# Re-timing the differential-attention pipeline inside the projection groups: step schedule, first head turn, head-norm and output-norm slots

A Trainium2 kernel in raw Bass, reviewed for correctness before it was run.

## The reference

~~~python
import math
import jax, jax.numpy as jnp
from jax import lax
import numpy as np
D_MODEL = 1024
BATCH = 1
SEQ = 512
DEPTH = 1
RET_HEADS = 8
RET_DK = 64
RET_DV = 128
RET_CHUNK = 128
DIFF_HEADS = 8
DIFF_DK = 64
DIFF_DV = 2 * DIFF_DK
Q_BLOCK = 128
EPS = 1e-6
RET_QK = RET_HEADS * RET_DK
RET_V = RET_HEADS * RET_DV
DIFF_QK = DIFF_HEADS * 2 * DIFF_DK
DIFF_V = DIFF_HEADS * DIFF_DV
IN_SPLITS = (RET_QK, RET_QK, RET_V, RET_V, DIFF_QK, DIFF_QK, DIFF_V, DIFF_V, D_MODEL, D_MODEL)
N_IN = 2 * RET_QK + 2 * RET_V + 2 * DIFF_QK + 2 * DIFF_V + 2 * D_MODEL
def rms_norm(x, g):
    xf = x.astype(jnp.float32)
    xf = xf * lax.rsqrt(jnp.mean(xf * xf, axis=-1, keepdims=True) + EPS)
    return xf * g.astype(jnp.float32)
def retention(q, k, v):
    B, S, H, dk = q.shape
    dv = v.shape[-1]
    C = RET_CHUNK
    n = S // C
    log_gamma = jnp.log1p(-jnp.exp2(-5.0 - jnp.arange(H, dtype=jnp.float32)))
    pos = jnp.arange(C, dtype=jnp.float32)
    rel = pos[:, None] - pos[None, :]
    inner_decay = jnp.where(rel >= 0, jnp.exp(jnp.maximum(rel, 0.0)[None] * log_gamma[:, None, None]), 0.0)
    q_decay = jnp.exp((pos + 1.0)[None] * log_gamma[:, None])
    k_decay = jnp.exp((C - 1.0 - pos)[None] * log_gamma[:, None])
    chunk_decay = jnp.exp(C * log_gamma)
    def to_chunks(t):
        return t.astype(jnp.float32).reshape(B, n, C, H, t.shape[-1]).transpose(1, 0, 3, 2, 4)
    qc = to_chunks(q)
    kc = to_chunks(k) * (dk ** -0.5)
    vc = to_chunks(v)
    def step(state, inp):
        qi, ki, vi = inp
        scores = jnp.einsum('bhnd,bhmd->bhnm', qi, ki) * inner_decay
        out = (jnp.einsum('bhnm,bhme->bhne', scores, vi)
               + jnp.einsum('bhnd,bhde->bhne', qi, state) * q_decay[..., None])
        state = (state * chunk_decay[:, None, None]
                 + jnp.einsum('bhmd,bhme->bhde', ki * k_decay[..., None], vi))
        return state, out
    state0 = jnp.zeros((B, H, dk, dv), jnp.float32)
    _, out = lax.scan(step, state0, (qc, kc, vc))
    return out.transpose(1, 0, 3, 2, 4).reshape(B, S, H, dv)
def diff_attention(q, k, v, lam):
    B, S, H, _, dk = q.shape
    slopes = jnp.exp2(-8.0 * jnp.arange(1, H + 1, dtype=jnp.float32) / H)
    q = q.astype(jnp.float32) * (dk ** -0.5)
    k = k.astype(jnp.float32)
    v = v.astype(jnp.float32)
    outs = []
    for i in range(S // Q_BLOCK):
        start, end = i * Q_BLOCK, (i + 1) * Q_BLOCK
        qb = q[:, start:end]
        kb = k[:, :end]
        vb = v[:, :end]
        dist = (jnp.arange(start, end)[:, None] - jnp.arange(end)[None, :]).astype(jnp.float32)
        s = jnp.einsum('bqhjd,bkhjd->bhjqk', qb, kb) - slopes[None, :, None, None, None] * dist
        s = jnp.where(dist >= 0, s, -jnp.inf)
        p = jax.nn.softmax(s, axis=-1)
        a = p[:, :, 0] - lam * p[:, :, 1]
        outs.append(jnp.einsum('bhqk,bkhe->bqhe', a, vb))
    return jnp.concatenate(outs, axis=1)
def first_inputs(seed: int = 0) -> dict:
    key = jax.random.key(seed)
    ks = jax.random.split(key, 15)
    f32 = jnp.float32
    n = lambda k, s: jax.random.normal(k, s, f32)
    return {
        "x": n(ks[0], (BATCH, SEQ, D_MODEL)),
        "norm_g": 1.0 + 0.02 * n(ks[1], (DEPTH, D_MODEL)),
        "w_in": n(ks[2], (DEPTH, D_MODEL, N_IN)) * D_MODEL ** -0.5,
        "ret_norm_g": 1.0 + 0.02 * n(ks[3], (DEPTH, RET_V)),
        "ret_w_o": n(ks[4], (DEPTH, RET_V, D_MODEL)) * RET_V ** -0.5,
        "diff_q_norm_g": 1.0 + 0.02 * n(ks[5], (DEPTH, DIFF_DK)),
        "diff_k_norm_g": 1.0 + 0.02 * n(ks[6], (DEPTH, DIFF_DK)),
        "diff_lq1": 0.1 * n(ks[7], (DEPTH, DIFF_DK)),
        "diff_lk1": 0.1 * n(ks[8], (DEPTH, DIFF_DK)),
        "diff_lq2": 0.1 * n(ks[9], (DEPTH, DIFF_DK)),
        "diff_lk2": 0.1 * n(ks[10], (DEPTH, DIFF_DK)),
        "diff_sub_norm_g": 1.0 + 0.02 * n(ks[11], (DEPTH, DIFF_V)),
        "diff_w_o": n(ks[12], (DEPTH, DIFF_V, D_MODEL)) * DIFF_V ** -0.5,
        "w_out": n(ks[13], (DEPTH, D_MODEL, D_MODEL)) * D_MODEL ** -0.5,
    }
def first_block(x, norm_g, w_in, ret_norm_g, ret_w_o, diff_q_norm_g, diff_k_norm_g,
              diff_lq1, diff_lk1, diff_lq2, diff_lk2, diff_sub_norm_g, diff_w_o, w_out):
    B, S, _ = x.shape
    split_idx = [int(v) for v in np.cumsum(IN_SPLITS)[:-1]]
    for l in range(DEPTH):
        h = rms_norm(x, norm_g[l]).astype(x.dtype)
        z = jnp.einsum('bsd,dn->bsn', h, w_in[l])
        (q_r, k_r, v_r, gate_r, q_d, k_d, v_d, gate_d,
         mg_r, mg_d) = jnp.split(z, split_idx, axis=-1)
        o_r = retention(q_r.reshape(B, S, RET_HEADS, RET_DK),
                        k_r.reshape(B, S, RET_HEADS, RET_DK),
                        v_r.reshape(B, S, RET_HEADS, RET_DV))
        o_r = rms_norm(o_r, ret_norm_g[l].reshape(RET_HEADS, RET_DV)).reshape(B, S, RET_V)
        o_r = (o_r * jax.nn.silu(gate_r.astype(jnp.float32))).astype(x.dtype)
        y_r = jnp.einsum('bse,ed->bsd', o_r, ret_w_o[l])
        lam_init = 0.8 - 0.6 * math.exp(-0.3 * l)
        lam = (jnp.exp(jnp.sum(diff_lq1[l].astype(jnp.float32) * diff_lk1[l].astype(jnp.float32)))
               - jnp.exp(jnp.sum(diff_lq2[l].astype(jnp.float32) * diff_lk2[l].astype(jnp.float32)))
               + lam_init)
        qd = rms_norm(q_d.reshape(B, S, DIFF_HEADS, 2, DIFF_DK), diff_q_norm_g[l])
        kd = rms_norm(k_d.reshape(B, S, DIFF_HEADS, 2, DIFF_DK), diff_k_norm_g[l])
        o_d = diff_attention(qd, kd, v_d.reshape(B, S, DIFF_HEADS, DIFF_DV), lam)
        o_d = rms_norm(o_d, diff_sub_norm_g[l].reshape(DIFF_HEADS, DIFF_DV)) * (1.0 - lam_init)
        o_d = (o_d.reshape(B, S, DIFF_V) * jax.nn.silu(gate_d.astype(jnp.float32))).astype(x.dtype)
        y_d = jnp.einsum('bse,ed->bsd', o_d, diff_w_o[l])
        m = jax.nn.sigmoid(mg_r) * y_r + jax.nn.sigmoid(mg_d) * y_d
        x = (x + jnp.einsum('bsd,de->bse', m, w_out[l])).astype(x.dtype)
    return x
D_MIX = D_MODEL
A_HEAD_DIM = 64
A_HEADS = (D_MIX // 2) // A_HEAD_DIM
A_WIDTH = A_HEADS * A_HEAD_DIM
DILATED_PATTERNS = ((128, 1), (512, 4), (2048, 16))
BLOCK = 128
B_HEADS = 8
QK_NOPE_DIM = 64
QK_ROPE_DIM = 32
V_HEAD_DIM = (D_MIX - A_WIDTH) // B_HEADS
B_WIDTH = B_HEADS * V_HEAD_DIM
Q_LORA_RANK = 256
KV_LORA_RANK = 128
ROPE_THETA = 10000.0
REL_BUCKETS = 32
REL_MAX_DISTANCE = 2048
IN_SPLITS_2 = (A_WIDTH, A_WIDTH, A_WIDTH, A_WIDTH,
             Q_LORA_RANK, KV_LORA_RANK, QK_ROPE_DIM, B_WIDTH)
IN_COLS = sum(IN_SPLITS_2)
def rmsnorm(t, gain):
    tf = t.astype(jnp.float32)
    return tf * lax.rsqrt(jnp.mean(tf * tf, axis=-1, keepdims=True) + EPS) * gain.astype(jnp.float32)
def rope(t, cos, sin):
    t1, t2 = jnp.split(t, 2, axis=-1)
    return jnp.concatenate([t1 * cos - t2 * sin, t1 * sin + t2 * cos], axis=-1)
def t5_bucket(dist):
    max_exact = REL_BUCKETS // 2
    d = jnp.maximum(dist.astype(jnp.float32), 1.0)
    large = max_exact + (jnp.log(d / max_exact) / math.log(REL_MAX_DISTANCE / max_exact)
                         * (REL_BUCKETS - max_exact)).astype(jnp.int32)
    large = jnp.minimum(large, REL_BUCKETS - 1)
    return jnp.where(dist < max_exact, dist, large)
def dilated_pattern(q, k, v, rel_bias, window, dilation):
    B, S, H, D = q.shape
    steps = window // dilation
    span = dilation * BLOCK
    Sp = -(-S // span) * span
    nb = Sp // span
    pad = ((0, 0), (0, Sp - S), (0, 0), (0, 0))
    def blocks(t):
        return jnp.pad(t, pad).reshape(B, nb, BLOCK, dilation, H, D)
    def with_prev(t):
        prev = jnp.pad(t[:, :-1], ((0, 0), (1, 0), (0, 0), (0, 0), (0, 0), (0, 0)))
        return jnp.concatenate([prev, t], axis=2)
    qb = blocks(q)
    kw = with_prev(blocks(k))
    vw = with_prev(blocks(v))
    qi = jnp.arange(BLOCK)[:, None]
    ki = jnp.arange(2 * BLOCK)[None, :]
    j = qi + BLOCK - ki
    bias = rel_bias[t5_bucket(jnp.maximum(j, 0) * dilation)]
    bias = jnp.transpose(bias, (2, 0, 1)).astype(jnp.float32)
    valid = ((j >= 0) & (j <= steps))[None] & \
        ((jnp.arange(nb)[:, None, None] > 0) | (ki >= BLOCK)[None])
    s = jnp.einsum('bnqrhd,bnkrhd->bnrhqk', qb, kw) * (A_HEAD_DIM ** -0.5) + bias
    s = jnp.where(valid[None, :, None, None], s, -jnp.inf)
    m = jnp.max(s, axis=-1, keepdims=True)
    p = jnp.exp(s - m)
    den = jnp.sum(p, axis=-1)
    den_q = jnp.transpose(den, (0, 1, 4, 2, 3))
    o = jnp.einsum('bnrhqk,bnkrhd->bnqrhd', p, vw) / den_q[..., None]
    o = o.reshape(B, Sp, H, D)[:, :S]
    m = jnp.transpose(m[..., 0], (0, 1, 4, 2, 3)).reshape(B, Sp, H)[:, :S]
    den = den_q.reshape(B, Sp, H)[:, :S]
    return o, m, den
def dilated_window_attention(q, k, v, rel_bias):
    outs, log_dens = [], []
    for window, dilation in DILATED_PATTERNS:
        o, m, den = dilated_pattern(q, k, v, rel_bias, window, dilation)
        outs.append(o)
        log_dens.append(m + jnp.log(den))
    alpha = jax.nn.softmax(jnp.stack(log_dens, axis=0), axis=0)
    return jnp.sum(alpha[..., None] * jnp.stack(outs, axis=0), axis=0)
def latent_attention(c_q, c_kv, k_rope_in, positions, q_c_gain, w_uq, kv_c_gain, w_ukv,
                     qn_gain, qr_gain, kn_gain, kr_gain):
    B, S, _ = c_q.shape
    q = jnp.matmul(rmsnorm(c_q, q_c_gain), w_uq.astype(jnp.float32))
    q = q.reshape(B, S, B_HEADS, QK_NOPE_DIM + QK_ROPE_DIM)
    kv = jnp.matmul(rmsnorm(c_kv, kv_c_gain), w_ukv.astype(jnp.float32))
    kv = kv.reshape(B, S, B_HEADS, QK_NOPE_DIM + V_HEAD_DIM)
    q_nope = rmsnorm(q[..., :QK_NOPE_DIM], qn_gain)
    q_rope = rmsnorm(q[..., QK_NOPE_DIM:], qr_gain)
    k_nope = rmsnorm(kv[..., :QK_NOPE_DIM], kn_gain)
    v = kv[..., QK_NOPE_DIM:]
    k_rope = rmsnorm(k_rope_in, kr_gain)
    inv_freq = ROPE_THETA ** (-jnp.arange(0, QK_ROPE_DIM, 2, dtype=jnp.float32) / QK_ROPE_DIM)
    ang = positions.astype(jnp.float32)[..., None] * inv_freq
    cos, sin = jnp.cos(ang), jnp.sin(ang)
    q_rope = rope(q_rope, cos[:, :, None], sin[:, :, None])
    k_rope = rope(k_rope, cos, sin)
    scale = (QK_NOPE_DIM + QK_ROPE_DIM) ** -0.5
    nb = S // BLOCK
    qn_b = q_nope.reshape(B, nb, BLOCK, B_HEADS, QK_NOPE_DIM).transpose(1, 0, 2, 3, 4)
    qr_b = q_rope.reshape(B, nb, BLOCK, B_HEADS, QK_ROPE_DIM).transpose(1, 0, 2, 3, 4)
    kpos = jnp.arange(S)
    def one_block(args):
        qn, qr, i = args
        s = (jnp.einsum('bqhd,bkhd->bhqk', qn, k_nope)
             + jnp.einsum('bqhd,bkd->bhqk', qr, k_rope)) * scale
        qpos = i * BLOCK + jnp.arange(BLOCK)
        s = jnp.where((qpos[:, None] >= kpos[None, :])[None, None], s, -jnp.inf)
        p = jax.nn.softmax(s, axis=-1)
        return jnp.einsum('bhqk,bkhd->bqhd', p, v)
    o = lax.map(one_block, (qn_b, qr_b, jnp.arange(nb)))
    return o.transpose(1, 0, 2, 3, 4).reshape(B, S, B_WIDTH)
def hybrid_layer(x, positions, rel_bias, norm_gain, w_in, a_q_gain, a_k_gain, q_c_gain, w_uq,
                 kv_c_gain, w_ukv, qn_gain, qr_gain, kn_gain, kr_gain, w_out):
    B, S, _ = x.shape
    h = rmsnorm(x, norm_gain)
    proj = jnp.matmul(h, w_in.astype(jnp.float32))
    idx = np.cumsum(IN_SPLITS_2)[:-1].tolist()
    q_a, k_a, v_a, z_a, c_q, c_kv, k_rope, z_b = jnp.split(proj, idx, axis=-1)
    q_a = rmsnorm(q_a.reshape(B, S, A_HEADS, A_HEAD_DIM), a_q_gain)
    k_a = rmsnorm(k_a.reshape(B, S, A_HEADS, A_HEAD_DIM), a_k_gain)
    v_a = v_a.reshape(B, S, A_HEADS, A_HEAD_DIM)
    o_a = dilated_window_attention(q_a, k_a, v_a, rel_bias).reshape(B, S, A_WIDTH)
    o_b = latent_attention(c_q, c_kv, k_rope, positions, q_c_gain, w_uq, kv_c_gain, w_ukv,
                           qn_gain, qr_gain, kn_gain, kr_gain)
    mixed = jnp.concatenate([o_a * jax.nn.silu(z_a), o_b * jax.nn.silu(z_b)], axis=-1)
    out = jnp.matmul(mixed, w_out.astype(jnp.float32))
    return (x.astype(jnp.float32) + out).astype(x.dtype)
def second_inputs(seed: int = 0) -> dict:
    key = jax.random.key(seed)
    ks = jax.random.split(key, 18)
    f32 = jnp.float32
    def nrm(k, shape, scale):
        return jax.random.normal(k, shape, f32) * scale
    def gain(k, shape):
        return 1.0 + 0.05 * jax.random.normal(k, shape, f32)
    x = jax.random.normal(ks[0], (BATCH, SEQ, D_MODEL), f32)
    offsets = jax.random.randint(ks[1], (BATCH, 1), 0, 1024, dtype=jnp.int32)
    positions = (jnp.arange(SEQ, dtype=jnp.int32)[None, :] + offsets).astype(jnp.int32)
    return {
        "x": x,
        "positions": positions,
        "rel_bias": nrm(ks[2], (REL_BUCKETS, A_HEADS), 0.1),
        "norm_gain": gain(ks[3], (DEPTH, D_MODEL)),
        "w_in": nrm(ks[4], (DEPTH, D_MODEL, IN_COLS), D_MODEL ** -0.5),
        "a_q_gain": gain(ks[5], (DEPTH, A_HEAD_DIM)),
        "a_k_gain": gain(ks[6], (DEPTH, A_HEAD_DIM)),
        "q_c_gain": gain(ks[7], (DEPTH, Q_LORA_RANK)),
        "w_uq": nrm(ks[8], (DEPTH, Q_LORA_RANK, B_HEADS * (QK_NOPE_DIM + QK_ROPE_DIM)), Q_LORA_RANK ** -0.5),
        "kv_c_gain": gain(ks[9], (DEPTH, KV_LORA_RANK)),
        "w_ukv": nrm(ks[10], (DEPTH, KV_LORA_RANK, B_HEADS * (QK_NOPE_DIM + V_HEAD_DIM)), KV_LORA_RANK ** -0.5),
        "qn_gain": gain(ks[11], (DEPTH, QK_NOPE_DIM)),
        "qr_gain": gain(ks[12], (DEPTH, QK_ROPE_DIM)),
        "kn_gain": gain(ks[13], (DEPTH, QK_NOPE_DIM)),
        "kr_gain": gain(ks[14], (DEPTH, QK_ROPE_DIM)),
        "w_out": nrm(ks[15], (DEPTH, D_MIX, D_MODEL), D_MIX ** -0.5),
    }
def second_block(x, positions, rel_bias, norm_gain, w_in, a_q_gain, a_k_gain, q_c_gain, w_uq,
              kv_c_gain, w_ukv, qn_gain, qr_gain, kn_gain, kr_gain, w_out):
    for l in range(DEPTH):
        x = hybrid_layer(x, positions, rel_bias, norm_gain[l], w_in[l], a_q_gain[l], a_k_gain[l],
                         q_c_gain[l], w_uq[l], kv_c_gain[l], w_ukv[l], qn_gain[l], qr_gain[l],
                         kn_gain[l], kr_gain[l], w_out[l])
    return x
def setup_inputs(seed=0):
    out = dict(first_inputs(seed))
    for name, value in second_inputs(seed + 1).items():
        if name != "x":
            out[name + "_2"] = value
    return out
def reference(
    x, norm_g, w_in, ret_norm_g, ret_w_o, diff_q_norm_g, diff_k_norm_g, diff_lq1, diff_lk1,
    diff_lq2, diff_lk2, diff_sub_norm_g, diff_w_o, w_out, positions_2, rel_bias_2, norm_gain_2,
    w_in_2, a_q_gain_2, a_k_gain_2, q_c_gain_2, w_uq_2, kv_c_gain_2, w_ukv_2, qn_gain_2,
    qr_gain_2, kn_gain_2, kr_gain_2, w_out_2,
):
    x = first_block(
        x, norm_g, w_in, ret_norm_g, ret_w_o, diff_q_norm_g, diff_k_norm_g, diff_lq1, diff_lk1,
        diff_lq2, diff_lk2, diff_sub_norm_g, diff_w_o, w_out,
    )
    return second_block(
        x, positions_2, rel_bias_2, norm_gain_2, w_in_2, a_q_gain_2, a_k_gain_2, q_c_gain_2,
        w_uq_2, kv_c_gain_2, w_ukv_2, qn_gain_2, qr_gain_2, kn_gain_2, kr_gain_2, w_out_2,
    )
_drawn_inputs = setup_inputs
def setup_inputs(seed=0):
    import zlib
    import numpy as np
    out = dict(_drawn_inputs(seed))
    spreads = {}
    factors = {'norm_g': 3.206,
     'ret_norm_g': 8.0,
     'diff_q_norm_g': 8.0,
     'diff_k_norm_g': 8.0,
     'diff_lq1': 200.0,
     'diff_lk1': 53.648,
     'diff_lq2': 8.0,
     'diff_lk2': 8.0,
     'diff_sub_norm_g': 8.0,
     'rel_bias_2': 8.0,
     'norm_gain_2': 6.105,
     'a_q_gain_2': 8.0,
     'a_k_gain_2': 8.0,
     'q_c_gain_2': 8.0,
     'kv_c_gain_2': 8.0,
     'qn_gain_2': 8.0,
     'qr_gain_2': 8.0,
     'kn_gain_2': 8.0,
     'kr_gain_2': 8.0}
    for name, (base, spread) in spreads.items():
        noise = np.random.default_rng([zlib.crc32(name.encode()), seed]).standard_normal(out[name].shape)
        drawn = base * np.exp(spread * noise) if base else spread * noise
        out[name] = __import__('jax').numpy.asarray(drawn.astype(out[name].dtype))
    for name, factor in factors.items():
        out[name] = (out[name] * factor).astype(out[name].dtype)
    return out
~~~

## The kernel before

This version passed the check below.

Parts that the change does not touch are left out, as marked.

~~~python
from contextlib import ExitStack
import math
import numpy as np
import concourse.bass as bass
from concourse import mybir
F32 = mybir.dt.float32
F32R = mybir.dt.float32r
I32 = mybir.dt.int32
ALU = mybir.AluOpType
ACT = mybir.ActivationFunctionType
AX = mybir.AxisListType
P = 128
S = 512
D = 1024
TT = S // P
KD = D // P
EPS = 1e-6
MASKED = -1.0e30
RH, RDK, RDV = 8, 64, 128
H, DK, DV = 8, 64, 128
N_IN = 9216
A_W = 512
QL, KVL, ROPE, NOPE = 256, 128, 32, 64
IN2 = 4 * A_W + QL + KVL + ROPE + A_W
LAM_INIT = 0.8 - 0.6
MLA_K = NOPE + ROPE
RAW_SLOTS, CHUNK = 2, 2
SPLIT_SLOTS = 4
NCOL = 44
TOP = 3.0e38
Z_CQ, Z_KCAT, Z_QLAT = 1536, 1536, 2304
RSQRT_MAGIC = 1597463007.0
ROUND_MAGIC = 1.5 * 2.0 ** 23
TWO_PI_PARTS = (6.28125, 0.00193023681640625, 5.0663948059082e-06, 9.8371e-10)
# ... lines 35 to 37 left out
    g += [("w_in", 512 * i, 512, KD, "copy", 512 * i) for i in range(1, 4)]
    g += [("w_in", 7168 + 512 * i, 512, KD, "tanhT", 512 * i) for i in range(2)]
    g += [("w_in", 2048 + 512 * i, 512, KD, "gate", 512 * i) for i in range(2)]
    g += [("ret_w_o", 512 * i, 512, KD, "mixT", 512 * i) for i in range(2)]
    for what, pair in (("qk", 0), ("vg", 0), ("qk", 1), ("vg", 1), ("qk", 2), ("qk", 3), ("vg", 2), ("vg", 3)):
        c0, c1 = (3072, 4096) if what == "qk" else (5120, 6144)
        g += [("w_in", (c0 + 256 * pair, c1 + 256 * pair), 512, KD, what, pair)]
    g += [("w_in", 8192 + 512 * i, 512, KD, "tanhT", 512 * i) for i in range(2)]
    g += [("diff_w_o", 512 * i, 512, KD, "mixaddT", 512 * i) for i in range(2)]
    g += [("w_out", 512 * i, 512, KD, "residualT", 512 * i) for i in range(2)]
    g += [("w_in_2", 2048, 416, KD, "copy", Z_CQ)]
    g += [("w_in_2", 512 * i, 512, KD, "copy", 512 * i) for i in range(2)]
    g += [("w_uq_2", 384 * i, 384, QL // P, "copy", Z_QLAT + 384 * i) for i in range(2)]
    g += [("w_in_2", 1024, 512, KD, "copy", 1024)]
    g += [("w_ukv_2", 512 * i, 512, KVL // P, "copykv", 512 * i) for i in range(2)]
    g += [("w_in_2", 1536, 512, KD, "gateT", 0), ("w_in_2", 2464, 512, KD, "gateT", 512)]
    g += [("w_out_2", 512 * i, 512, KD, "residualT", 512 * i) for i in range(2)]
    return g
GROUPS = plan()
NG = len(GROUPS)
NK = [g[3] for g in GROUPS]
SLAB0 = [sum(NK[:i]) for i in range(NG)]
GROUP_OF = [g for g in range(NG) for _ in range(NK[g])]
CHUNKS = [(g, k, min(CHUNK, NK[g] - k)) for g in range(NG) for k in range(0, NK[g], CHUNK)]
CHUNK_OF = [c for c, (_, _, n) in enumerate(CHUNKS) for _ in range(n)]
CHUNK_START = [SLAB0[g] + k for g, k, _ in CHUNKS]
BY_ACT = [g[4] in ("copy", "copykv", "queryT", "qk", "vg") for g in GROUPS]
BY_DVE = [g[4] == "vg" or not act for g, act in zip(GROUPS, BY_ACT)]
DMAS = [len(GROUPS[g][1]) if GROUPS[g][4] in ("qk", "vg") else 1 for g, _, _ in CHUNKS]
RAW_DUE = [16 * sum(DMAS[c % RAW_SLOTS:c + 1:RAW_SLOTS]) for c in range(len(CHUNKS))]
BY_COLUMN = [g[4].endswith("T") for g in GROUPS]
TANHS = [g for g in range(NG) if GROUPS[g][4] == "tanhT"]
G_RET_OUT, G_DIFF_OUT, G_OUT, G_LAYER2, G_UQ, G_UKV, G_OUT2 = 8, 20, 22, 24, 27, 30, 34
G_ROW, G_LAM, G_RET0, G_RET, G_LAT, G_CT, G_VALUES, G_GATES = 1, 2, 3, 4, 24, 26, 29, 32
G_QD, G_DIFF, G_DIFF0, G_DIFF1 = 10, 11, 11, 19
G_QK, G_VG = (10, 12, 14, 15), (11, 13, 16, 17)
HEAD_NORM = {10: 0, 12: 1, 14: 2, 15: 3, 25: 0, 26: 512}
TURNED = {G_RET_OUT: 8, G_DIFF_OUT: 16}
TURN0 = {g: KD * i for i, g in enumerate(TURNED)}
TURN_LAT = KD * len(TURNED)
XT_DMA = [0, 1, 2, 2, 3, 3, 4, 4]
WARM = 4
DIFF_STEPS = ((42, 0), (94, 11), (158, 31), (198, 49), (272, 86))
def diff_due(v):
    for (v0, n0), (v1, n1) in zip(DIFF_STEPS, DIFF_STEPS[1:]):
        if v < v1:
            return max(0, n0 + (n1 - n0) * (v - v0 + 1) // (v1 - v0))
    return DIFF_STEPS[-1][1]
def turn_count(w, i):
    return 2 * w + 2 - i
HEAD_SUMS = {4: 0, 7: 1, 9: 2, 11: 3}
NORM_STEPS = range(12, 28, 2)
OUT_NORM_STEPS = range(8, 24, 2)
def keys_spread_at(w):
    v = next(v for v in range(300) if diff_due(v) >= 10 * (w - 1) + 4) if w else TT * KD
    return 2 * math.ceil((v / TT + 5.6) / 2)
KEYS_SPREAD = {keys_spread_at(w): w for w in range(H)}
RET_SLAB = SLAB0[G_RET0]
RET_STEPS = 4 * (RH // 2 + 1)
def ret_step_of(s):
    n = s - RET_SLAB
    return divmod(n, 4) if 0 <= n < RET_STEPS else (None, None)
def in_diff(g):
    return G_DIFF0 <= g <= G_DIFF1
HEAD_STEPS = 3 * (4 * H + 2) + 1
HEADS_FIRST = 23
def heads_slot_of(g, k):
    return TT * (SLAB0[g] + k - SLAB0[G_VALUES])
def heads_due(v):
    return max(0, min(HEAD_STEPS, v - HEADS_FIRST + 1))
def since_gates(g, k, t):
    e = heads_slot_of(g, k) + t
    for gg in (G_GATES, G_GATES + 1):
        end = heads_slot_of(gg, KD)
        if -TT <= e - end <= TT:
            return gg, e - end
    return None, None
def in_heads(g):
    return G_VALUES <= g <= G_OUT2
def in_steps(g):
    return in_diff(g) or in_heads(g)
def turn_at(n):
    p, c = divmod(n + 5, 4)
    if not 1 <= p < H:
        return None
    if p < H // 2:
        return (p, c - 2) if c >= 2 else None
    return p, c
def turn_number(p, c):
    return 2 * p + c if p < H // 2 else H + 4 * (p - H // 2) + c
QUERY_SUMS = {2 * i + 8: i for i in range(8)}
KEY_SUMS = {41 + i: 8 + i for i in range(4)}
LATENT_PIECES = (23, 25, 27, 29, 31, *range(45, 57))
ROTATIONS = {32 + i: i for i in range(14)}
GATE_TANH, GATE_LAST = {-2: 0, -1: 1, 1: 2, 2: 3}, {0: 0, 1: 1, 3: 2, 4: 3}
GATE_STEP = {19: 0, 20: 1, 21: 2, 22: 3, 29: 4, 30: 5, 31: 6}
SPLIT_STEP = {20: 0, 21: 1, 22: 2, 28: 3, 30: 4, 31: 5, 32: 6, 34: 7}
def normed_in(g):
    return in_diff(g) and g - 1 in HEAD_NORM
NORMED_INPUT = [g[0] in ("w_in", "w_in_2") for g in GROUPS]
def shape_constants():
# ... lines 139 to 159 left out
    small = np.concatenate([k_decay, q_decay, chunk_cols, np.tile(inv_freq[None], (P, 1))], 1).astype(f)
    return {
# ... lines 162 to 165 left out
        "c_logc": np.tile(logc[None], (H, 1)).astype(f),
    }
def build(nc, a):
    with ExitStack() as ctx:
        def sb(name, shape, dt, scope=ctx):
            return scope.enter_context(nc.sbuf_tensor(name, shape, dt))
        def sem(name):
            return ctx.enter_context(nc.semaphore(name))
# ... lines 174 to 253 left out
        bias_dram = nc.dram_tensor("bias_dram", [H, 640], F32)
        rms_dram = nc.dram_tensor("rms_dram", [2, S], F32)
        Z = [ctx.enter_context(nc.psum_tensor(f"Z{i}", [P, 512], F32)) for i in range(4)]
        A = [ctx.enter_context(nc.psum_tensor(f"A{i}", [P, 512], F32)) for i in range(4)]
# ... lines 258 to 307 left out
        LAG = 2
# ... lines 309 to 326 left out
        LATENT_SQUARES = [("q", i) for i in range(2 * TT)] + [("k", t) for t in range(TT)]
# ... lines 328 to 374 left out
        def _(sp):
# ... lines 376 to 392 left out
            def keys_spread(w):
# ... lines 394 to 396 left out
                for j in range(2):
                    for half in halves:
                        sp.dma_start(k_stack[half, stack_slot(w, j), :, :].bitcast(F32), keys_once[halves[j], :, :].bitcast(F32)).then_inc(k_in, 16)
            x_turned(0, 1)
            first_slab(0)
# ... lines 402 to 422 left out
            for c in range(5, len(CHUNKS)):
                g, k, n = CHUNKS[c]
                if g == G_LAM and k == 6:
                    sp.wait_ge(row_ready, 1)
                    sp.dma_start(bias_dram[:, :], bias_row).then_inc(row_out, 16)
                    sp.wait_ge(row_out, 16)
                if SLAB0[g] + k - SLAB0[G_DIFF0] in KEYS_SPREAD:
                    keys_spread(KEYS_SPREAD[SLAB0[g] + k - SLAB0[G_DIFF0]])
                if g == G_DIFF_OUT + 1 and k == 0:
                    sp.wait_ge(p_t, 4 * H)
# ... lines 433 to 459 left out
        def _(act):
# ... lines 461 to 472 left out
            def take(g, t):
# ... lines 474 to 495 left out
                elif kind == "vg":
# ... lines 497 to 502 left out
                    else:
                        act.wait_ge(z_by_dve, dve_evacs[G_VG[arg - 1]] + t + 3)
                    act.activation(tmp[:, t % 2, 0:256], Z[t][:, 256:512], ACT.Tanh,
                                   scale=rms[:, 0, 1, t:t + 1]).then_inc(gd_tanh, 1)
# ... lines 507 to 561 left out
            def latent_square(q):
# ... lines 563 to 572 left out
                else:
                    t, half = divmod(i, 2)
                    src = z_sb[:, t, Z_QLAT + 384 * half:Z_QLAT + 384 * (half + 1)]
                    dst = tmp[:, q % 2, 0:384]
                act.activation(dst, src, ACT.Square).then_inc(lat_square, 1)
# ... lines 578 to 590 left out
            def diff_queries(w):
# ... lines 592 to 596 left out
                if w >= 2:
                    act.wait_ge(s_mm, 8 * (w - 1))
                for j, half in enumerate(halves):
                    act.copy(q_stack[half, stack_slot(w, j), :], q_once[half, :]).then_inc(q_hi, 1)
            def diff_keys(w):
                act.wait_ge(qk_t, turn_count(w, 1))
# ... lines 603 to 609 left out
            def diff():
                N = 4 * H
# ... lines 612 to 637 left out
            def heads():
                N = 4 * H
# ... lines 640 to 658 left out
                    act.activation(probs[:, n % 4, j, 0:w], probs[:, n % 4, j, 0:w], ACT.Exp, bias=nmax[:, j, n:n + 1],
                                   scale=-1.0, accum_out=rsum[:, n, j:j + 1]).then_inc(h_exp, 1)
                for n in range(N + 2):
                    if n >= 5 and n % 4 == 1 and n < N:
                        pair_row(n // 4 - 1)
                    if n < N:
                        exps(n, 0)
                        exps(n, 1)
                    if n >= 4 and n % 4 == 0:
                        pair_spread(n // 4 - 1)
                    yield
                    if turn_at(n):
                        heads_turned(*turn_at(n))
                    yield
                    if n == N:
                        pair_row(H - 1)
                    split(n)
                    yield
                split(N + 2)
                yield
            def heads_slot(g, k, steps):
                v = heads_slot_of(g, k)
                hi(SLAB0[g] + k + 3)
                if g == G_VALUES and k == 5:
                    heads_turned(0, 0)
                    heads_turned(0, 1)
                if g == G_VALUES and 2 <= k < 6:
                    latent_square(2 * k - 4)
                    latent_square(2 * k - 3)
                for t in range(TT):
                    if g == G_GATES and k == 0:
                        latent_square(2 * TT + t)
                    for _ in range(heads_due(v + t) - heads_due(v + t - 1)):
                        next(steps)
                    gg, e = since_gates(g, k, t)
                    if e in GATE_TANH:
                        take(gg, GATE_TANH[e])
                    if k == NK[g] - 1 and GROUPS[g][4] != "gateT":
                        take(g, t)
            def diff_slot(g, k, steps):
                s, v = SLAB0[g] + k, TT * (KD * (g - G_DIFF0) + k)
                hi(s + 3)
                if g == G_DIFF0 and k == KD - 1:
                    diff_keys(0)
                    diff_queries(0)
                if g + 1 in TURNED and k >= 4:
                    turned(oT_hi[:, k - 4, :], turn_gain(g + 1, k - 4))
                for t in range(TT):
                    for _ in range(diff_due(v + t) - diff_due(v + t - 1)):
                        next(steps)
                    if g - 1 in TANHS and t == 2 and 1 <= k <= TT:
                        mix_row(g - 1, k - 1)
                    if k == KD - 1:
                        take(g, t)
            act.dma_start(cols_in[:, :], a["cols"]).then_inc(g_loaded, 16)
            act.wait_ge(warm, 1)
            act.activation(tmp[:, 1, 0:1], tmp[:, 0, 0:1], ACT.Copy, scale=1.0)
            act.wait_ge(g_loaded, 16)
            x_high(0)
            for k in range(SPLIT_SLOTS):
                hi(k)
                if k:
                    x_high(k)
            for k in range(SPLIT_SLOTS, KD):
                x_high(k)
            act.wait_ge(cols_ready, 1)
            act.activation(cols[:, 35:36], cols_in[:, 35:36], ACT.Copy, scale=DK ** -0.5)
            steps, head_steps = diff(), heads()
            for g in range(NG + 1):
                n = NK[g] if g < NG else 0
                for k in range(0 if g in (0, G_RET_OUT) or in_steps(g - 1) else min(n, 2)):
                    hi(SLAB0[g] + k)
                    retention(SLAB0[g] + k - 3)
                    if g - 1 in TURNED and k == 0:
                        turned(oT_hi[:, KD - 1, :], turn_gain(g - 1, KD - 1))
                if g - 1 == G_ROW:
                    rms_written(0)
                if g and not in_steps(g - 1):
                    retention((SLAB0[g] if g < NG else 0) - 1)
                    for t in range(TT):
                        take(g - 1, t)
                    if n > 2:
                        hi(SLAB0[g] + 2)
                    if g - 1 == G_LAM:
                        act.wait_ge(lam_dots, 1)
                        act.activation(lam[:, 2:4], lam[:, 0:2], ACT.Exp).then_inc(lam_exps, 1)
                if in_diff(g):
                    for k in range(KD):
                        diff_slot(g, k, steps)
# ... lines 748 to 794 left out
        def _(pool):
# ... lines 796 to 840 left out
            def latent_queries(step):
# ... lines 842 to 844 left out
                rope = q4[:, :, :, NOPE:MLA_K]
                half = ROPE // 2
                t1, t2 = rope[:, :, :, 0:half], rope[:, :, :, half:ROPE]
                a1, a2 = (gateT[:, i, :].rearrange("p (t h f) -> p t h f", t=TT, h=H) for i in range(2))
                (sin1, sin2), (cos1, cos2) = ([v.unsqueeze(2).broadcast_to([P, TT, H, half]) for v in vs]
                                              for vs in (sin_q, cos_q))
                t = step % TT
# ... lines 852 to 872 left out
            def diff():
                N = 4 * H
# ... lines 875 to 887 left out
            def heads():
                N = 4 * H
                def gate(n):
                    if n in GATE_STEP:
                        p = GATE_STEP[n]
                        pool.wait_ge(pair_out, p + 1)
                        pool.wait_ge(th_used, 8 + p + 1)
                        pool.tensor_tensor(o_raw(p), o_raw(p), gateT[:, p, :],
                                           ALU.mult).then_inc(pair_gated, 1)
                def row_gated(p):
                    pool.wait_ge(row_evicted, p + 1)
                    pool.wait_ge(th_used, 8 + p + 1)
                    pool.tensor_tensor(o_raw(p), o_raw(p), gateT[:, p, :], ALU.mult).then_inc(pair_first, 1)
                def low(n):
                    if n in SPLIT_STEP:
                        p = SPLIT_STEP[n]
                        hi_, lo_ = pair_split(p)
                        pool.wait_ge(pair_hi, p + 1)
                        pool.tensor_tensor(lo_, o_raw(p), hi_, ALU.subtract).then_inc(pair_lo, 1)
                for n in range(N + 2):
                    low(n - 1)
                    if n == N + 1:
                        row_gated(H - 1)
                    yield
                    yield
                    gate(n)
                    yield
                low(N + 2)
                yield
            def heads_slot(g, k, steps):
                v = heads_slot_of(g, k)
                lo(SLAB0[g] + k + 3)
                for t in range(TT):
                    for _ in range(heads_due(v + t) - heads_due(v + t - 1)):
                        next(steps)
                    if v + t in ROTATIONS:
                        latent_queries(ROTATIONS[v + t])
            def diff_slot(g, k, steps):
                v = TT * (KD * (g - G_DIFF0) + k)
                lo(SLAB0[g] + k + 3)
                if g == G_DIFF0 and k == 1:
                    diff_bias(0)
                for half in range(2):
                    if normed_in(g) and k < 2:
                        t = 2 * k + half
                        pool.wait_ge(z_by_act, act_evacs[g - 1] + t + 1)
                        square(normed(g - 1, t), 512, squares_d)
                    for _ in range(diff_due(v + 2 * half + 1) - diff_due(v + 2 * half - 1)):
                        next(steps)
            steps, head_steps = diff(), heads()
            for g in range(NG + 1):
                n = NK[g] if g < NG else 0
                for k in range(0 if g and in_steps(g - 1) else min(n, 3)):
                    lo(SLAB0[g] + k)
                    retention(SLAB0[g] + k - 3)
                    key_square(SLAB0[g] + k - SLAB0[G_UQ] - 1)
                if in_diff(g):
                    for k in range(KD):
                        diff_slot(g, k, steps)
                    continue
                if in_heads(g):
                    for k in range(NK[g]):
                        heads_slot(g, k, head_steps)
                    continue
                for k in range(3, n):
                    lo(SLAB0[g] + k)
                    retention(SLAB0[g] + k - 3)
                    if g and g - 1 in HEAD_NORM and k < 7:
                        t = k - 3
                        pool.wait_ge(z_by_act, act_evacs[g - 1] + t + 1)
                        square(normed(g - 1, t), 512, squares_2)
        @block.vector
        def _(dve):
            chain = [0]
            def link(ins):
                ins.then_inc(dve_chain, 1)
                chain[0] += 1
                dve.wait_ge(dve_chain, chain[0])
            count = {"t": 0, "sq": 0, "th": 0}
            def rsqrt(n, parts=range(4), c0=0):
                v, y, w = rs_a[:, c0:c0 + n], rstd[:, c0:c0 + n], rs_b[:, c0:c0 + n]
                for part in parts:
                    if part == 0:
                        link(dve.tensor_scalar(w.bitcast(I32), v.bitcast(I32), 1, None, ALU.logical_shift_right))
                        link(dve.tensor_scalar(y.bitcast(I32), w.bitcast(I32), -1.0, RSQRT_MAGIC, ALU.mult, ALU.add))
                    else:
                        link(dve.tensor_tensor(w, y, y, ALU.mult))
# ... lines 975 to 1117 left out
            def gate_last(g, t):
# ... lines 1119 to 1121 left out
                dve.scalar_tensor_tensor(gt, tmp[:, t % 2, :], 1.0, gt, ALU.add, ALU.mult).then_inc(th_used, 1)
            def diff_heads_normed(half):
                n = H // 2 * (half + 1)
                dve.wait_ge(o_squared, TT * n)
                dve.wait_ge(o_out, n)
# ... lines 1127 to 1135 left out
                for t in range(TT):
                    yield
                    o = o_sb[:, t, 512 * half:512 * half + 512].rearrange("p (h e) -> p h e", h=H // 2)
                    r = rstd[:, 4 * t:4 * t + 4].unsqueeze(2).broadcast_to([P, H // 2, DV])
                    dve.tensor_tensor(o, o, r, ALU.mult).then_inc(o_normed, 1)
                yield
            def retention():
# ... lines 1143 to 1164 left out
                def head_sums(p):
                    for hh in range(2):
                        sum_squares(stat[:, 0:32].rearrange("p (t h) -> p t h", t=TT)[:, :, 2 * p + hh],
                                    bias[:, hh, :].rearrange("p (t e) -> p t e", t=TT))
                def heads_normed(half):
                    dve.wait_ge(sq_used, count["sq"])
                    n = RH // 2
                    link(dve.tensor_scalar(rs_a[:, 0:16].rearrange("p (t h) -> p t h", t=TT),
                                           stat[:, 0:32].rearrange("p (t h) -> p t h", t=TT)[:, :, n * half:n * (half + 1)],
                                           1.0 / DV, EPS, ALU.mult, ALU.add))
                    rsqrt(16)
                    for t in range(TT):
                        o = o_sb[:, t, 512 * half:512 * half + 512].rearrange("p (h e) -> p h e", h=n)
                        r = rstd[:, n * t:n * (t + 1)].unsqueeze(2).broadcast_to([P, n, DV])
                        dve.tensor_tensor(o, o, r, ALU.mult).then_inc(o_normed, 1)
# ... lines 1180 to 1193 left out
            def diff():
                N = 4 * H
                for n in range(N + 4):
# ... lines 1197 to 1210 left out
                                                     nmax[:, j, n:n + 1]).then_inc(s_max, 1)
                    if i == 1 and h + 1 < H:
                        keys_low(h + 1)
                    if 0 <= n - LAG < N:
                        m = n - LAG
                        wm = P * (m % 4 + 1)
                        dve.wait_ge(p_t, m + 1)
                        if m >= 2:
                            dve.wait_ge(o_mm, m - 1)
                        dve.tensor_copy(pT[:, 0, m % 2, 0:wm], A[2][:, 0:wm]).then_inc(p_out, 1)
                    if i == 3 and n >= 7:
                        hd = h - 1
                        dve.wait_ge(o_squared, TT * (hd + 1))
                        if hd % 2 == 0:
                            dve.wait_ge(z_by_dve, dve_evacs[G_VG[hd // 2] + 1])
                        o = o_sb[:, :, DV * hd:DV * (hd + 1)]
                        dve.tensor_tensor(o, A[3][:, :].rearrange("p (t e) -> p t e", t=TT), o,
                                          ALU.mult).then_inc(o_out, 1)
                    if 1 <= n < N + 1:
                        m = n - 1
                        wm = P * (m % 4 + 1)
                        dve.wait_ge(s_scaled, m + 1)
                        p0 = diff_probs(0, m, wm)
                        dve.scalar_tensor_tensor(p0, p0, rinv[:, m, 0:1], diff_probs(1, m, wm), ALU.mult,
                                                 ALU.add).then_inc(s_comb, 1)
                    if i == 2 and h + 1 < H:
                        queries_low(h + 1)
                    yield
                    if i in (0, 1) and h + 1 < H:
                        yield
                    yield
            def queries_low(w):
                for j, half in enumerate(halves):
                    dve.wait_ge(q_hi, 2 * w + j + 1)
                    slot = stack_slot(w, j)
                    dve.tensor_tensor(q_stack[halves[1 - j], slot, :], q_once[half, :], q_stack[half, slot, :],
                                      ALU.subtract).then_inc(q_lo, 1)
            def keys_low(w):
                dve.wait_ge(k_hi, w + 1)
                dve.tensor_tensor(keys_once[:, 1, :], k_once[:, :], keys_once[:, 0, :], ALU.subtract).then_inc(k_lo, 1)
            def diff_slot(g, k, steps, norms):
                v = TT * (KD * (g - G_DIFF0) + k)
                if g == G_DIFF0 + 1 and k == 0:
                    keys_low(0)
                    queries_low(0)
                for t in range(TT):
                    if normed_in(g) and TT * k + t in HEAD_SUMS:
                        head_sums(HEAD_SUMS[TT * k + t], squares_d)
                    for _ in range(diff_due(v + t) - diff_due(v + t - 1)):
                        next(steps)
                    if normed_in(g) and TT * k + t in NORM_STEPS:
                        next(norms[g])
                    if g == G_VG[3] and TT * k + t in OUT_NORM_STEPS:
                        next(norms["first"])
                    if g == G_DIFF1 and k in (5, 6):
                        next(norms["second"])
                    if k == KD - 1:
                        take(g, t)
                if g + 1 in TURNED and k >= 4:
                    turned(oT_lo[:, k - 4, :], oT_hi[:, k - 4, :], turn_gain(g + 1, k - 4))
            def heads():
                N = 4 * H
                def scores(n, j):
                    p, i = divmod(n, 4)
                    w = P * (i + 1)
                    slot = 2 * (p % 2) + j
                    if i == 0 and p < H // 2:
                        dve.wait_ge(dil_in[slot], 16 * (p // 2 + 1))
                    if n == 4 * (H // 2) and j == 0:
                        dve.wait_ge(causal_in, 16)
                    b = head_bias(slot)[:, w - 1::-1] if p < H // 2 else dist[:, S - w:S]
                    if n >= 4:
                        dve.wait_ge(h_pt, 2 * (n - 4) + j + 1)
                    dve.wait_ge(h_mm, 2 * (max(n, 4 * p + 1) if p < H // 2 else n) + j + 1)
                    dve.tensor_tensor_reduce(probs[:, n % 4, j, 0:w], A[j][:, score_columns(i, p < H // 2)], b, -1.0, TOP,
                                             ALU.add, ALU.min, nmax[:, j, n:n + 1]).then_inc(h_max, 1)
                def turned_probs(m, j):
                    p, i = divmod(m, 4)
                    used = p - 1 if i == 0 else p
                    dve.wait_ge(h_pt, 2 * m + j + 1)
                    if used > 0:
                        dve.wait_ge(h_o, used)
                    dve.tensor_copy(turned_place(m, j),
                                    A[2][:, 0:P * (i + 1)].rearrange("p (b s) -> p b s", s=P)).then_inc(h_pt_out, 1)
                def pair_end(p):
                    if p == H - 1:
                        dve.wait_ge(pair_first, 1)
                    dve.wait_ge(h_o, p + 1 if p < H - 1 else H + 1)
                    dve.scalar_tensor_tensor(o_raw(p), A[3][:, :], 0.5, o_raw(p), ALU.mult, ALU.mult).then_inc(pair_out, 1)
                scores(0, 0)
                scores(0, 1)
                for n in range(N + 2):
                    if 0 <= n - 2 < N:
                        turned_probs(n - 2, 1)
                    if n >= 6 and n % 4 == 2 and n < N:
# ... lines 1306 to 1320 left out
            def heads_slot(g, k, steps, norms):
                v = heads_slot_of(g, k)
                for t in range(TT):
# ... lines 1324 to 1326 left out
                    for _ in range(heads_due(v + t) - heads_due(v + t - 1)):
                        next(steps)
                    if v + t in LATENT_PIECES:
                        next(norms)
                    if k == NK[g] - 1:
                        if GROUPS[g][4] == "gateT":
# ... lines 1333 to 1338 left out
            def rotate(view, heads, cos, sin, scr):
                half = ROPE // 2
                t1, t2 = view[:, :, :, 0:half], view[:, :, :, half:ROPE]
                n = TT * heads * half
                a1, a2 = (scr[:, i, 0:n].rearrange("p (t h f) -> p t h f", t=TT, h=heads) for i in range(2))
                c = cos.unsqueeze(2).broadcast_to([P, TT, heads, half])
                s_ = sin.unsqueeze(2).broadcast_to([P, TT, heads, half])
                link(dve.tensor_tensor(a1, t1, s_, ALU.mult))
                link(dve.tensor_tensor(a2, t2, s_, ALU.mult))
# ... lines 1348 to 1429 left out
            for g in range(NG):
                if in_diff(g):
                    for k in range(KD):
                        diff_slot(g, k, steps, norms)
# ... lines 1434 to 1474 left out
                if g == G_RET0:
# ... lines 1476 to 1478 left out
                    dve.wait_ge(row_out, 16)
                    next(ret_steps)
                if g in (G_RET, G_RET + 1):
                    next(ret_steps)
                if g == G_LAT:
                    latent_start()
                if g in HEAD_NORM and not in_diff(g + 1):
                    head_norm(g, squares_2, g + 1 == G_CT)
        @block.tensor
        def _(pe):
# ... lines 1489 to 1573 left out
            def diff():
                N = 4 * H
# ... lines 1576 to 1589 left out
                def outputs(m):
# ... lines 1591 to 1594 left out
                    if im == 0 and hm % 2 == 0:
                        pe.wait_ge(z_by_act, act_evacs[G_VG[hm // 2] + 1])
                    for kb in range(im + 1):
                        kk = slice(P * kb, P * (kb + 1))
# ... lines 1599 to 1630 left out
            def heads_turn(p, c):
# ... lines 1632 to 1638 left out
                K = P if p < H // 2 else MLA_K
# ... lines 1640 to 1644 left out
            def heads():
                N = 4 * H
# ... lines 1647 to 1719 left out
            def turn_when_ready(g, k):
                half = k // 4
                if k % 4 == 0:
                    if g == G_RET_OUT:
                        pe.wait_ge(r_xe, RH)
                        pe.wait_ge(th_used, 4 * (half + 1))
                    else:
                        pe.wait_ge(o_normed, 4 * (half + 3))
                if g == G_DIFF_OUT and k == 3:
                    pe.wait_ge(o_out, H)
                turn(o_sb, k)
            def project(g):
                _, _, width, nk, kind, _ = GROUPS[g]
                if G_RET_OUT <= g < G_RET_OUT + 2 or G_DIFF_OUT <= g < G_DIFF_OUT + 2:
                    a_hi, a_lo, k0 = oT_hi, oT_lo, 0
                elif G_UQ <= g < G_UQ + 2 or G_UKV <= g < G_UKV + 2:
                    a_hi, a_lo, k0 = cT_hi, cT_lo, 0 if g < G_UKV else 2
                else:
                    a_hi, a_lo, k0 = hT_hi, hT_lo, 0
                if g == 0:
                    pe.wait_ge(x_hi, 1)
                    pe.wait_ge(hi_ready, 1)
                    for t in range(TT):
                        pe.matmul(Z[t][:, :], w_hi[:, 0, P * t:P * (t + 1)], hT_hi[:, 0, :], start=True, stop=False)
                    pe.wait_ge(x_lo, 1)
                    for t in range(TT):
                        pe.matmul(Z[t][:, :], w_hi[:, 0, P * t:P * (t + 1)], hT_lo[:, 0, :], start=False, stop=False)
                    pe.wait_ge(lo_ready, 1)
                    for t in range(TT):
                        last = pe.matmul(Z[t][:, :], w_lo[:, 0, P * t:P * (t + 1)], hT_hi[:, 0, :], start=False, stop=False)
                    last.then_inc(slab_used, 1)
                for k in range(0 if g else 1, nk):
                    s = SLAB0[g] + k
                    if g == 0:
                        pe.wait_ge(x_lo, k + 1)
                    if g in TURNED:
                        pe.wait_ge(t_lo, TURN0[g] + k + 1)
                    if g == G_OUT:
                        pe.wait_ge(m_low, k + 1)
                    if g == G_LAYER2:
                        pe.wait_ge(x2_low, k + 1)
                    if g == G_OUT2:
                        pe.wait_ge(pair_lo, k + 1)
                    if g >= G_OUT2:
                        a_hi, a_lo = (cT_hi, cT_lo) if k < 3 else (hT_hi, hT_lo)
                    if k == KD - 1 and g == G_DIFF0:
                        diff_turn(0, 1)
                        diff_turn(0, 0)
                    if k == 5 and g == G_VALUES:
                        pe.wait_ge(head_normed, 24)
                        heads_turn(0, 0)
                        heads_turn(0, 1)
                    if g + 1 in TURNED and k >= 4:
                        turn_when_ready(g + 1, k - 4)
                    sl = s % SPLIT_SLOTS
                    pe.wait_ge(lo_ready, s + 1)
                    for t in range(TT):
                        if k == 0 and g:
                            z_freed(pe, g - 1, t)
                        tt = slice(P * t, P * (t + 1))
                        if BY_COLUMN[g]:
                            r_hi, r_lo = mixed(k) if G_OUT <= g < G_OUT + 2 else (a_hi[:, k, :], a_lo[:, k, :])
                            last = mm3(Z[t][:, :], w_hi[:, sl, tt], w_lo[:, sl, tt], r_hi, r_lo, k == 0, k == nk - 1)
                        else:
                            last = mm3(Z[t][:, 0:width], a_hi[:, k0 + k, tt], a_lo[:, k0 + k, tt],
                                       w_hi[:, sl, 0:width], w_lo[:, sl, 0:width], k == 0, k == nk - 1)
                        if k == nk - 1:
                            last.then_inc(z_ready, 1)
                        elif t == TT - 1:
                            last.then_inc(slab_used, 1)
                        if t == 1:
                            retention(s)
                        if in_diff(g):
                            v = TT * (KD * (g - G_DIFF0) + k) + t
                            for _ in range(diff_due(v) - diff_due(v - 1)):
                                next(steps)
                        if in_heads(g):
                            v = heads_slot_of(g, k) + t
                            for _ in range(heads_due(v) - heads_due(v - 1)):
                                next(head_steps)
                    if g in TURNED and 2 <= k < 6:
                        turn_when_ready(g, k + 2)
                    if g == G_LAYER2 and k == 7:
                        pe.wait_ge(x2_sum, 1)
                        pe.wait_ge(t_lo, TURN_LAT)
                        for t in range(TT):
                            last = pe.matmul(A[3][:, t:t + 1], gateT[:, 0, P * t:P * (t + 1)], cols[:, 41:42],
                                             start=True, stop=True)
# ... lines 1808 to 1826 left out
def kernel(**inputs):
# ... lines 1828 to 1849 left out
    args = {n: nc.dram_tensor(f"in_{n}", v.shape, mybir.dt.from_np(v.dtype), kind="ExternalInput").ap()
            for n, v in arrays.items()}
    args["out"] = nc.dram_tensor("out", (D, S), F32, kind="ExternalOutput").ap()
# ... lines 1853 to 1856 left out
~~~

## The change

The differential-attention steps are interleaved with projection matmuls at slots counted by `v`. This version starts the steps later, reshapes their rate over groups 11 to 19, and moves the first head's turn from the end of group 11 to the third slab of group 12. The Pool squares, DVE head sums and norm steps are spread more evenly over their group, and the first output norm is stretched from group 17 into group 18. The aim is to keep the PE from waiting on DVE, ACT and Pool.

~~~diff
--- before.py
+++ after.py
@@ -76,21 +76,23 @@
 TURN0 = {g: KD * i for i, g in enumerate(TURNED)}
 TURN_LAT = KD * len(TURNED)
 XT_DMA = [0, 1, 2, 2, 3, 3, 4, 4]
 WARM = 4
-DIFF_STEPS = ((42, 0), (94, 11), (158, 31), (198, 49), (272, 86))
+DIFF_STEPS = ((52, 0), (98, 11), (158, 31), (184, 45), (198, 49), (222, 61), (228, 62), (272, 86))
 def diff_due(v):
     for (v0, n0), (v1, n1) in zip(DIFF_STEPS, DIFF_STEPS[1:]):
         if v < v1:
             return max(0, n0 + (n1 - n0) * (v - v0 + 1) // (v1 - v0))
     return DIFF_STEPS[-1][1]
 def turn_count(w, i):
     return 2 * w + 2 - i
-HEAD_SUMS = {4: 0, 7: 1, 9: 2, 11: 3}
-NORM_STEPS = range(12, 28, 2)
-OUT_NORM_STEPS = range(8, 24, 2)
+HEAD_SUMS = {5: 0, 8: 1, 11: 2, 14: 3}
+NORM_STEPS = range(15, 31, 2)
+OUT_NORM_STEPS = range(10, 42, 4)
+FIRST_TURN = TT * KD + 8
+SQUARES_AT = {1: 0, 2: 1, 4: 2, 6: 3}
 def keys_spread_at(w):
-    v = next(v for v in range(300) if diff_due(v) >= 10 * (w - 1) + 4) if w else TT * KD
+    v = next(v for v in range(300) if diff_due(v) >= 10 * (w - 1) + 4) if w else FIRST_TURN + TT
     return 2 * math.ceil((v / TT + 5.6) / 2)
 KEYS_SPREAD = {keys_spread_at(w): w for w in range(H)}
 RET_SLAB = SLAB0[G_RET0]
 RET_STEPS = 4 * (RH // 2 + 1)
@@ -697,9 +699,9 @@
                         take(g, t)
             def diff_slot(g, k, steps):
                 s, v = SLAB0[g] + k, TT * (KD * (g - G_DIFF0) + k)
                 hi(s + 3)
-                if g == G_DIFF0 and k == KD - 1:
+                if v == FIRST_TURN:
                     diff_keys(0)
                     diff_queries(0)
                 if g + 1 in TURNED and k >= 4:
                     turned(oT_hi[:, k - 4, :], turn_gain(g + 1, k - 4))
@@ -927,10 +929,10 @@
                 lo(SLAB0[g] + k + 3)
                 if g == G_DIFF0 and k == 1:
                     diff_bias(0)
                 for half in range(2):
-                    if normed_in(g) and k < 2:
-                        t = 2 * k + half
+                    if normed_in(g) and 2 * k + half in SQUARES_AT:
+                        t = SQUARES_AT[2 * k + half]
                         pool.wait_ge(z_by_act, act_evacs[g - 1] + t + 1)
                         square(normed(g - 1, t), 512, squares_d)
                     for _ in range(diff_due(v + 2 * half + 1) - diff_due(v + 2 * half - 1)):
                         next(steps)
@@ -1249,9 +1251,9 @@
                 dve.wait_ge(k_hi, w + 1)
                 dve.tensor_tensor(keys_once[:, 1, :], k_once[:, :], keys_once[:, 0, :], ALU.subtract).then_inc(k_lo, 1)
             def diff_slot(g, k, steps, norms):
                 v = TT * (KD * (g - G_DIFF0) + k)
-                if g == G_DIFF0 + 1 and k == 0:
+                if v == FIRST_TURN + TT:
                     keys_low(0)
                     queries_low(0)
                 for t in range(TT):
                     if normed_in(g) and TT * k + t in HEAD_SUMS:
@@ -1259,9 +1261,9 @@
                     for _ in range(diff_due(v + t) - diff_due(v + t - 1)):
                         next(steps)
                     if normed_in(g) and TT * k + t in NORM_STEPS:
                         next(norms[g])
-                    if g == G_VG[3] and TT * k + t in OUT_NORM_STEPS:
+                    if v + t - TT * KD * (G_VG[3] - G_DIFF0) in OUT_NORM_STEPS:
                         next(norms["first"])
                     if g == G_DIFF1 and k in (5, 6):
                         next(norms["second"])
                     if k == KD - 1:
@@ -1761,9 +1763,9 @@
                     if g == G_OUT2:
                         pe.wait_ge(pair_lo, k + 1)
                     if g >= G_OUT2:
                         a_hi, a_lo = (cT_hi, cT_lo) if k < 3 else (hT_hi, hT_lo)
-                    if k == KD - 1 and g == G_DIFF0:
+                    if in_diff(g) and TT * (KD * (g - G_DIFF0) + k) == FIRST_TURN:
                         diff_turn(0, 1)
                         diff_turn(0, 0)
                     if k == 5 and g == G_VALUES:
                         pe.wait_ge(head_normed, 24)
~~~

## The check

The check is the build for the chip, then a run in the instruction-level simulator with its race detector on. The run must end, and the outputs must be finite and agree with the reference within bounds. The ways it can end:

A. it passes
B. a data race: two accesses to the same memory (SBUF, PSUM or DRAM) that nothing orders, a PSUM bank conflict among them
C. a semaphore race: a wait that different increments can meet, or an increment or clear that is not ordered with a wait and can change what the wait sees
D. deadlock or hang: instructions wait on each other for ever, whether the build finds the cycle, the simulator stops, or the run times out
E. NaN or inf turns up in an output or on the way
F. wrong values: finite, but they differ from the reference by more than the check allows
G. a read of memory that was never written or still holds another tile's data, or an access out of bounds
H. the build refuses the kernel: no space, an operand or instruction that the hardware rules do not allow, or a check of the builder such as low-precision accumulation
I. the chip stops the program with an error

## The review, before the run

The change moves instructions within each engine's stream. It adds no buffer, semaphore or arithmetic. The risks are a step count that no longer adds up, a cyclic wait from a new order, and an ordering that the old order implied.

**Step counts.** The DVE generator yields 36·2 + 7·2 = 86 times, and the table still ends in `(272, 86)`. `diff_due` is 0 up to v=51 and continuous at every joint: 11 at 97/98, 31 at 157/158, 45 at 183/184, 49 at 197/198, 61 at 221/222, 62 at 227/228. All engines finish by v=271, and the `G_DIFF_OUT` turns start at v=272, as before.

**`KEYS_SPREAD`.** Two heads on one slab would lose a spread and hang the PE. `keys_low` falls at v = 44, 68, 106, 136, 163, 182, 207, 231, giving slabs 18, 24, 34, 40, 48, 52, 58, 64. They are distinct, even, and therefore chunk starts.
- Too early: at those slots ACT has asked only for slab `v//4 + 3`: 14, 20, 29, 37, 43, 48, 54, 60. All lie below the blocked slab.
- Too late: with two raw chunks, SP should reach slab s near ACT slot s−8: 10, 16, 26, 32, 40, 44, 50, 56. The heads' first score steps on PE fall in slots 14, 23, 31, 38, 43, 49, 54, 60. Safe.

**First turn.** `FIRST_TURN` is 40, so g=12, k=2 on PE and ACT, and DVE follows at v=44. The three conditions each match once. Pair 0's last norm step is v=29, so PE's wait is on earlier DVE work. ACT's `hi(s + 3)` before `diff_keys(0)` needs slab 9 released, which PE has already used. The first score step is v=56.

**Squares and sums.** `SQUARES_AT` covers t=0..3 once, at relative v 2, 4, 8, 12; the sums are at 5, 8, 11, 14. With two square buffers, square 2 needs sum 0 (5 before 8) and square 3 needs sum 1 (8 before 12). Every edge goes forward in v. The buffer's depth is in omitted code; a single buffer would make square 1 wait behind the DVE step at v=68.

**Norm before turn.** `NORM_STEPS` keeps eight entries, ending at v = 29, 93, 157, 189. Heads 2, 4 and 6 should turn in the extra segment after the first yield: steps 12, 32 and 52 at v = 100, 159, 203. Pair 2 is tight: step 31 is also at v=157 and DVE runs it before the last norm step. That blocks only if PE turns before issuing work that this step waits for. The extra yield under `if i in (0, 1) and h + 1 < H` indicates a separate segment.

**V and gates.** Group 16 is evacuated at v=188..191. A[3] is held until `o_out` at i=3, so `outputs(16)` belongs at n=19, v=197 or later. PE has by then issued all the matmuls behind `z_by_act`. Gates for heads 4 and 6 are needed at v=217 and 255, after 191 and 223.

**Output norm.** `range(10, 42, 4)` still gives eight steps, v=202..230. `o_out` reaches 4 at v=197; PE needs `o_normed` 12 at v=272; `norms["second"]` starts at v=276. The generators sharing `rs_a`, `rstd` and `rs_b` do not overlap.

**Lost implied order.** Formerly ACT's group 11 evacuation followed `diff_keys(0)`, hence pair 0's norm. Now it does not. That would matter if `squares_d` shared `tmp`. The visible wait `dve_evacs[G_VG[arg - 1]] + t + 3` names the previous vg group as `tmp`'s last reader, so sharing is unlikely. Other reuses have their own waits or follow score steps.

PSUM: the turn precedes every score step, as before. Shapes, dtypes and numerics are untouched.

The least trusted place is the tie at v=157, followed by the group 11 order.

Chances: A 0.86, B 0.04, C 0.01, D 0.06, E 0.005, F 0.01, G 0.005, H 0.005, I 0.005.

Forecast: A

## The result

The version passed the check.

## An earlier try

An earlier version of this change deadlocked:

~~~text
DeadlockException: Deadlock detected!
simulate(): machine quiescent with 19 timeline(s) still parked — deadlock:
  core 0 I-1027: parked on DeviceAcquire { device: Engine { engine: Activation, component: WAIT_STAGE }, role: OTHER, parts: DeviceParts { mask: 65535, mode: 0 } }
  core 0 I-1027: parked on SemWait { wait: SyncWait { sync_type: semaphore, id: 198, ant_name: Some("s_max"), wait_mode: sem_ge_imm, wait_value: Some(5), wait_reg: None }, receive_overhead_ns: 8 }
  core 0 I-1029: parked on DeviceAcquire { device: Engine { engine: Activation, component: WAIT_STAGE }, role: OTHER, parts: DeviceParts { mask: 65535, mode: 0 } }
  core 0 I-1031: parked on DeviceAcquire { device: Engine { engine: Activation, component: WAIT_STAGE }, role: OTHER, parts: DeviceParts { mask: 65535, mode: 0 } }
  core 0 I-212: parked on SemWait { wait: SyncWait { sync_type: semaphore, id: 156, ant_name: Some("lo_ready"), wait_mode: sem_ge_imm, wait_value: Some(110), wait_reg: None }, receive_overhead_ns: 0 }
  core 0 I-2549: parked on SemWait { wait: SyncWait { sync_type: semaphore, id: 167, ant_name: Some("sq_used"), wait_mode: sem_ge_imm, wait_value: Some(13), wait_reg: None }, receive_overhead_ns: 35 }
[cut]
~~~

From that version to this one:

~~~diff
--- before.py
+++ after.py
@@ -83,18 +83,19 @@
         if v < v1:
             return max(0, n0 + (n1 - n0) * (v - v0 + 1) // (v1 - v0))
     return DIFF_STEPS[-1][1]
 def turn_count(w, i):
     return 2 * w + 2 - i
 HEAD_SUMS = {5: 0, 8: 1, 11: 2, 14: 3}
 NORM_STEPS = range(15, 31, 2)
 OUT_NORM_STEPS = range(10, 42, 4)
 FIRST_TURN = TT * KD + 8
+SQUARES_AT = {1: 0, 2: 1, 4: 2, 6: 3}
 def keys_spread_at(w):
     v = next(v for v in range(300) if diff_due(v) >= 10 * (w - 1) + 4) if w else FIRST_TURN + TT
     return 2 * math.ceil((v / TT + 5.6) / 2)
 KEYS_SPREAD = {keys_spread_at(w): w for w in range(H)}
 RET_SLAB = SLAB0[G_RET0]
 RET_STEPS = 4 * (RH // 2 + 1)
 def ret_step_of(s):
     n = s - RET_SLAB
     return divmod(n, 4) if 0 <= n < RET_STEPS else (None, None)
@@ -923,20 +924,20 @@
                         next(steps)
                     if v + t in ROTATIONS:
                         latent_queries(ROTATIONS[v + t])
             def diff_slot(g, k, steps):
                 v = TT * (KD * (g - G_DIFF0) + k)
                 lo(SLAB0[g] + k + 3)
                 if g == G_DIFF0 and k == 1:
                     diff_bias(0)
                 for half in range(2):
-                    if normed_in(g) and k < 2:
-                        t = 2 * k + half
+                    if normed_in(g) and 2 * k + half in SQUARES_AT:
+                        t = SQUARES_AT[2 * k + half]
                         pool.wait_ge(z_by_act, act_evacs[g - 1] + t + 1)
                         square(normed(g - 1, t), 512, squares_d)
                     for _ in range(diff_due(v + 2 * half + 1) - diff_due(v + 2 * half - 1)):
                         next(steps)
             steps, head_steps = diff(), heads()
             for g in range(NG + 1):
                 n = NK[g] if g < NG else 0
                 for k in range(0 if g and in_steps(g - 1) else min(n, 3)):
                     lo(SLAB0[g] + k)
~~~

## Which parts matter

Each of these was run through the same check:

- the change without its part at lines 80 to 80 (from `DIFF_STEPS = ((42, 0), (94, 11), (158, 31), (198, 49), (272, 86))`) of the kernel before: passed the check
- the change without its part at lines 701 to 701 (from `if g == G_DIFF0 and k == KD - 1:`) of the kernel before: deadlocked ("DeadlockException: Deadlock detected! / simulate(): machine quiescent with 26 timeline(s) still parked — deadlock: /   core 0 I-187: parked on SemWait { wait: SyncWait { sync_type: semaphore, id: 156, ant_name: Some("lo_ready"), wait_mode: sem_ge_imm, wait_value: Some(100), wait_reg: None }, receive_overhead_ns: 0 }")

## Why

**Pool squares against DVE sums.** This is the place the earlier try decides. Its squares sat in the first four half-slots, at relative v 0, 2, 4 and 6, while the sums were already at `HEAD_SUMS = {5: 0, 8: 1, 11: 2, 14: 3}`.

If groups 0 to 10 have eight slabs each (the row of group 0 is left out), group 11 starts at slab 88 and group 13 at slab 104. The parked wait on `lo_ready` for 110 needs slab 109. Pool calls `lo(SLAB0[g] + k + 3)` for slab 109 in the slot of slab 106, so Pool had not got past that call. The parked wait on `sq_used` for 13 fits square t=2 of group 13, at v=68 in half-slot 2, if two buffers rotate and eight retention sums plus four sums of group 11 came before.

Code order on the two engines at that point:
- Pool: square t=2, then its step due at v=68. `diff_due` gives 11·17//46 = 4 there.
- DVE: step 4 at v=68, then sum 0 at v=69.

Pool waits for sum 0, and sum 0 stands behind DVE step 4. That step holds the score maxima of n=1 and `dve.wait_ge(s_scaled, m + 1)`. If that wait, or another in the step, needs Pool's step 4, the cycle is closed. Activation, parked on `s_max` for 5 (the first maximum of n=2), agrees with a DVE stopped there.

The only repair was `SQUARES_AT = {1: 0, 2: 1, 4: 2, 6: 3}`. Squares now sit at relative v 2, 4, 8 and 12. Square 2 (v=72) waits for sum 0 (v=69), and DVE's steps up to v=68 match Pool's steps up to v=71. Square 3 (relative 12) waits for sum 1 (relative 8). In the other direction each sum follows its square: 2 before 5, 4 before 8, 8 before 11, 12 before 14.

On this reading one buffer would put square 1 (v=68) behind sum 0 (v=69) and recreate the cycle, so the pass speaks for at least two.

The old schedule had a similar tie. Square 3, before Pool's step 6, waited for sum 1, after DVE's step 6 at v=70. That step is only the stretch between two `yield`s of n=1 and does no visible work.

**The first turn, in three streams.** ACT now tests `if v == FIRST_TURN:`, PE turns at the same slab, and DVE follows at `FIRST_TURN + TT`. With ACT's old line put back the run deadlocked.

Code order: on ACT, `diff_keys(0)` stands at v=28 in group 11, before that slot's `take(g, t)`. On PE, `z_freed(pe, g - 1, t)` at v=32 stands before the turn at v=40. ACT waits on `qk_t` for PE's turn, and PE waits for ACT to empty group 11's Z banks. ACT's wait is printed (`act.wait_ge(qk_t, turn_count(w, 1))`); the increment of `qk_t` and the body of `z_freed` are in lines left out, but the parked `lo_ready` for 100 fits. It needs slab 99, whose `hi` ACT issues only in the slot after the blocked one.

**Step table.** The visible DVE generator yields 86 times and the table still ends at `(272, 86)`. The change without its new table also passed, so the pass does not depend on the new rates. With the old table the first step falls at v=46, still after DVE's v=44.

**Norm slots.** `NORM_STEPS` and `OUT_NORM_STEPS` keep eight entries each. The latter now crosses into group 18, and the new test on `v + t - TT * KD * (G_VG[3] - G_DIFF0)` follows it there. The old test `g == G_VG[3]` with this range would have dropped the entries 34 and 38 (not run).

**Not settled.** The line of DVE's stuck wait is in the cut part. The bodies of `square`, `sum_squares` and the Pool and ACT `diff` generators are left out. The norm slots and the new sums were not run apart.

## On a chip

The pass covers simulated streams; nothing shown ran on a chip or measured time, so whether PE waits less is open. By the Trainium skill's SBUF page, a VectorE instruction with two SBUF inputs and a GpSimd instruction that reads SBUF can block each other for a whole instruction, so the moved squares may take other times there.

## The review in hindsight

The forecast was right, and the deciding step was the squares paragraph: "square 2 needs sum 0 (5 before 8) and square 3 needs sum 1 (8 before 12)". It compared program order on Pool and DVE with the diff steps in between. It even named the failing form: a single buffer "would make square 1 wait behind the DVE step at v=68". The earlier try stopped at that same step by the best reading of its waits, one square later.

The first-turn paragraph checked that the three conditions match once and that the weights were available. It did not state that PE's wait for group 11's Z banks forces ACT's line to move with PE's. The review met the moved order only as something lost, in a later paragraph ("Formerly ACT's group 11 evacuation followed `diff_keys(0)`"), while the run with ACT's old line deadlocked: with PE's turn at v=40 the new order is required.

The tie at v=157 was ranked as least trusted. The pass shows no deadlock there, but no run isolates it.

## What to carry to other kernels

When work is moved along hand-interleaved engine streams, write for each cross-engine wait the slot of the waiter and the slot of the increment, and list what stands before each in its own stream. A producer moved by one slot can fall behind a step that needs the waiter's next step, as with the sums at 5 and the squares at 4. When a hand-off that spans several engines is moved, check its new place in every stream: leaving one engine's half at the old slot deadlocked here.
